# A change to a kernel

A Trainium2 kernel in raw Bass. Each change is traced through the code before it is run; then its result is given, and at the end why.

## The inputs

From the reference program:

~~~python
D_MODEL = 1024
BATCH = 1
SEQ = 512
DEPTH = 2
D_MLSTM = D_MODEL
N_MLSTM_HEADS = 4
MLSTM_HEAD_DIM = D_MLSTM // N_MLSTM_HEADS
D_CONV = D_MODEL
N_CONV_GROUPS = 8
D_MIX = D_MLSTM + D_CONV
D_IN_PROJ = 2 * D_MLSTM + 2 * D_CONV
MLSTM_CONV_K = 4
CONFORMER_CONV_K = 31
CHUNK = 128
D_FF = 4 * D_MODEL
N_ADA = 6
EPS = 1e-6
DEPTH_2 = 1
HEAD_DIM = 64
A_HEADS = 8
A_KV_HEADS = 2
IDX_HEADS = 8
IDX_DIM = 64
TOPK_MAX = 256
B_HEADS = 8
B_KV_HEADS = 2
WINDOW = 128
Q_BLOCK = 128
D_FF_2 = 4 * D_MODEL
ROPE_THETA = 10000.0
RMS_EPS = 1e-6
LN_EPS = 1e-6
A_Q = A_HEADS * HEAD_DIM
A_KV = A_KV_HEADS * HEAD_DIM
IDX_Q = IDX_HEADS * IDX_DIM
B_Q = B_HEADS * HEAD_DIM
B_KV = B_KV_HEADS * HEAD_DIM
SPLIT_SIZES = (A_Q, A_KV, A_KV, IDX_Q, IDX_DIM, IDX_HEADS, B_Q, B_KV, B_KV, D_MODEL, D_MODEL)
D_IN = sum(SPLIT_SIZES)
_drawn_inputs = setup_inputs
def setup_inputs(seed=0):
    out = dict(first_inputs(seed))
    for name, value in second_inputs(seed + 1).items():
        if name != "x":
            out[name + "_2"] = value
    return out
def setup_inputs(seed=0):
    import zlib
    import numpy as np
    out = dict(_drawn_inputs(seed))
    spreads = {}
    factors = {'b_conv_m': 4.332,
     'g_mh': 3.299,
     'b_dw': 3.629,
     'b_cn': 6.398,
     'attn_norm_w_2': 5.682,
     'idx_k_norm_w_2': 8.0,
     'idx_k_norm_b_2': 8.0,
     'sinks_2': 33.28,
     'mlp_norm_w_2': 3.331,
     'final_norm_w_2': 8.011}
    for name, (base, spread) in spreads.items():
        noise = np.random.default_rng([zlib.crc32(name.encode()), seed]).standard_normal(out[name].shape)
        drawn = base * np.exp(spread * noise) if base else spread * noise
        out[name] = __import__('jax').numpy.asarray(drawn.astype(out[name].dtype))
    for name, factor in factors.items():
        out[name] = (out[name] * factor).astype(out[name].dtype)
    return out
~~~

## The kernel

This version passes the check below. Parts that the changes do not touch are left out, as marked.

~~~python
from contextlib import ExitStack
import numpy as np
import concourse.bass as bass
from concourse import mybir
ALU = mybir.AluOpType
ACT = mybir.ActivationFunctionType
F32 = mybir.dt.float32
F32R = mybir.dt.float32r
P = 128
T = 512
D = 1024
NT = D // P
LAYERS = 2
HEADS = 4
# ... lines 15 to 20 stand in the diff
CHAINED = 6
SHARED = 6
SHARES = NT - SHARED
TAP_TILE = 2
TAPS = (CONV_C - 1) * SHARES
TAPS_FROM = 11
RING = 4
KC = 4
# ... lines 29 to 36 left out
FF_TILES = 16
LAYER_TILES = O_FF + FF * FF_TILES
ADA_FIRST, ADA_GLU, ADA_UNITS, ADA_GROUP = 4, 8, 12, 3
FIRST_UNITS = (0, 2, 1, 3)
V_BADA, V_GPREM, V_GPOSTM, V_GPREF, V_GPOSTF, V_BCM, V_GMH, V_BDW, V_GCN, V_BCN = 0, 48, 56, 64, 72, 80, 88, 96, 104, 112
V_WCM, V_WDW = 128, 160
PARAM_DMAS = 15
class Signal:
    def __init__(self, sem, layer=0, group=0):
        self.sem, self.layer, self.group = sem, layer, group
# ... lines 47 to 58 left out
        self.eng, self.sem, self.n, self.loops, self.began = eng, sem, 0, [], []
    def did(self, instruction):
        instruction.then_inc(self.sem, 1)
        self.n += 1
        return self.n
    def wait(self, n=None):
        v = self.n if n is None else n
        for register, per in self.loops:
            v = register * per + v
        self.eng.wait_ge(self.sem, v)
# ... lines 69 to 72 left out
        _, per = self.loops.pop()
# ... lines 74 to 80 left out
        rows, columns = at
# ... lines 82 to 95 left out
    def chunk(self, tiles, finished=()):
        for at, n in finished:
# ... lines 98 to 125 left out
def o_head(h, e):
    return O_HEAD + 4 * h + e
# ... lines 128 to 165 left out
P_SCORES, P_GATE = 6, 9
# ... lines 167 to 204 left out
def program(nc, w, out):
    ctx = ExitStack()
    with ctx:
        def sb(name, shape, dt=F32):
            return ctx.enter_context(nc.sbuf_tensor(name, shape, dt))
        def ps(name):
            return ctx.enter_context(nc.psum_tensor(name, [P, T], F32))
        def sem(name):
            return ctx.enter_context(nc.semaphore(name))
        SLOT = NT * T
        HEAD_ROOM, ROWS_ROOM = 256, 248
        AROW, XROW = T + CONV_C - 1, T + CONV_M - 1
        SA, SB_, SC, SD = 0, SLOT, 2 * SLOT, 3 * SLOT
        SE = SD + NT * AROW
        SF = SE + NT * XROW + ROWS_ROOM
        SG, SH = SF + SLOT, SF + 2 * SLOT
# ... lines 221 to 227 left out
        region_f, region_r = Region(slots_f, starts), Region(slots_r, starts)
        def tile(slot, t, n=T):
            return region_f[:, slot + t * T:slot + t * T + n]
# ... lines 231 to 234 left out
        ring_low = sb("ring_low", [P, RING, KC, CW], F32R)
        ring_high = sb("ring_high", [P, RING, KC, CW], F32R)
        X = sb("X", [P, NT, T])
        ident = sb("ident", [P, P])
        ones = sb("ones", [P, P])
        upper = sb("upper", [P, P])
        param_cols = [sb(f"cols{l}", [P, T]) for l in range(LAYERS)]
        root = sb("root", [P, P])
# ... lines 243 to 248 stand in the diff
        ada_acc = sb("ada_acc", [P, T])
        scale = sb("scale", [P, 4 * NT])
        shift = sb("shift", [P, 2 * NT])
        cact = sb("cact", [P, NT])
        small = sb("small", [P, 64])
        ident_sums = sb("ident_sums", [P, 2 * HEADS])
        one_gain = sb("one_gain", [P, 2, 2, 2])
        zero = small[:, 0:1]
        bgate = small[0:8, 1:2]
        bgate_all = small[:, 1:2]
        eps_col = small[:, 2:3]
# ... lines 260 to 267 stand in the diff
        gate_pick = ident_sums[:]
        PB = [ps(f"product{i}") for i in range(4)]
        PM = [ps(f"side{i}") for i in range(4)]
        rb = PM[2][:]
        rb_out = PM[1][:]
        x_rows = region_f[:, SA:SA + BLK * D].rearrange("p (s d) -> p s d", s=BLK)
# ... lines 274 to 276 left out
        def gated(t, a=0, n=AROW):
            return region_f[:, SD + t * AROW + a:SD + t * AROW + a + n]
        def xm(t, a=0, n=XROW):
            return region_f[:, SE + t * XROW + a:SE + t * XROW + a + n]
        rows = [region_f[:, at:at + T].rearrange("p (r c) -> p r c", r=4) for at in (SH, SC + 7 * T)]
        def ada_raw(slot, b):
            return region_f[:, slot + b * 4 * T:slot + (b + 1) * 4 * T].rearrange("p (k c) -> p k c", k=4)
        FIRST_RAW = [SG, SC, SD, SE, SG, SF, SG, SF]
        vtok = region_f[:, SF:SF + BLK * D].rearrange("p (s c) -> p s c", s=BLK)
        first_rows = [ada_acc[:], sqt[:, 0, :]]
# ... lines 287 to 294 stand in the diff
        prob = region_f[:, SB_ + 4 * T:SB_ + 8 * T].rearrange("p (j c) -> p j c", j=BLK)
        wexp = [tile(SB_, j) for j in range(BLK)]
        dg = [prob[:, 3, 0:P], prob[:, 3, P:2 * P], prob[:, 3, 2 * P:3 * P], prob[:, 2, 0:P]]
        tap = [sqt[:, 0, :], sqt[:, 1, :], va[:, 0, :], va[:, 1, :]]
# ... lines 299 to 333 left out
        per = LAYER_CHUNKS // RING
# ... lines 335 to 338 left out
        head_done = Signal(sem("head_product_done"), 3 * HEADS)
        taken = [Signal(sem(f"product_taken{b}"), LAYER_TILES // 4, FF_TILES // 4) for b in range(4)]
# ... lines 341 to 378 left out
        gates_biased = Signal(sem("gates_biased"), 1)
# ... lines 380 to 402 stand in the diff
        r_small = Signal(sem("token_rstd_ready"))
        croot_ready = Signal(sem("group_root_ready"), 1)
# ... lines 405 to 411 stand in the diff
        hyh_ready = Signal(sem("head_out_high"), 8)
# ... lines 413 to 415 left out
        tap_ready = Signal(sem("tap_product_ready"), TAPS)
        tap_used = Signal(sem("tap_product_added"), TAPS)
# ... lines 418 to 468 left out
        pool_sem = sem("gpsimd_steps")
# ... lines 470 to 482 left out
        def head_square(t):
            return tile(SH, t)
        def prob_sum(hd):
            return tile(SA, 6 + hd % 2)
# ... lines 487 to 496 left out
        def wait(eng, place, signal, n):
            eng.wait_ge(signal.sem, place.value(signal, n))
# ... lines 499 to 507 left out
        def wait_taken(eng, place, o):
            wait(eng, place, taken[o % 4], o // 4 + 2)
        def wait_bank(eng, place, o):
            wait(eng, place, taken[o % 4], o // 4 + 1)
        def bank(o):
            return PB[o % 4]
        block = ctx.enter_context(nc.Block())
        @block.sync
        def _(sp):
# ... lines 517 to 582 left out
            for l in range(LAYERS):
# ... lines 584 to 627 left out
                for p in range(4):
                    load_pair(LAYER, I_OUT + 8 + 2 * p, w_out, 0, p * CW)
                    if l == 0:
                        if p == 0:
                            wait(sp, place, head_done, 3 * HEADS)
# ... lines 633 to 683 left out
        def _(pool):
            pool.memset(ones[:], 1.0).then_inc(pool_sem, 1)
            pool.memset(ident[:], 0.0).then_inc(pool_sem, 1)
# ... lines 687 to 693 stand in the diff
            pool.memset(one_col, 1.0).then_inc(pool_sem, 1)
            pool.affine_select(out=ident[:], in_=ident[:], compare_op=ALU.not_equal, fill=1.0, base=0,
# ... lines 696 to 702 stand in the diff
            pool.sem_inc(ada_summed.sem, 1)
            for b in range(4):
                pool.sem_inc(taken[b].sem, 1)
# ... lines 706 to 724 left out
            class Taps:
                def __init__(self):
                    self.added = 0
                def add(self, place, n):
                    for u in range(self.added, min(self.added + n, TAPS)):
# ... lines 730 to 732 left out
                        else:
                            wait(pool, place, tap_used, u + 1 - SHARES)
                        wait(pool, place, tap_ready, u + 1)
                        pool.tensor_tensor(tile(SC, t), tile(SC, t), tap[u % 4], ALU.add).then_inc(tap_used.sem, 1)
                    self.added = min(self.added + n, TAPS)
            for l in range(LAYERS):
# ... lines 739 to 748 left out
                def add_probs(hd):
                    for j in range(1, BLK):
                        wait(pool, place, p_ready, 4 * hd + j + 1)
                        if j == 1 and hd >= 2:
                            wait(pool, place, head_done, 3 * hd - 3)
# ... lines 754 to 758 left out
                for hd in range(HEADS):
                    add_probs(hd)
                    low_part(place, LAYER, I_OUT + AHEAD + hd)
                    wait(pool, place, sqn_ready, 2 * hd + 2)
                    pool.tensor_tensor(head_square(2 * hd), head_square(2 * hd), head_square(2 * hd + 1),
# ... lines 764 to 766 left out
                    if i >= I_FF - 4:
                        sum_outputs(place, 0, i - (I_FF - 5))
# ... lines 769 to 775 stand in the diff
                        low_part(Place(l, g), LAYER, i)
                for i in range(I_FF + AHEAD, I_FF + FF_CHUNKS):
# ... lines 778 to 782 left out
                for i in range(AHEAD):
# ... lines 784 to 790 stand in the diff
                               pattern=[[1, P]], channel_multiplier=-1).then_inc(masks_ready.sem, 1)
# ... lines 792 to 797 left out
        def _(act):
            steps = Steps(act, act_sem)
            def high_part(place, plan, i):
# ... lines 801 to 805 left out
                act.activation(whole(ring_high[:, s, :, :], n), whole(ring_f[:, s, :, :], n),
                               ACT.Copy).then_inc(high_ready.sem, 1)
# ... lines 808 to 822 left out
            def deviation(place, sums, n, signal, at=0):
                act.activation(root[:, at:at + sums.shape[1]], sums, ACT.Sqrt, bias=eps_col,
                               scale=1.0 / n).then_inc(signal.sem, 1)
            def output_stats(place, b, slot, gain, ready, weights):
                for t in range(NT):
# ... lines 828 to 830 left out
                    act.activation(out_square(b, t), tile(slot, t), ACT.Square).then_inc(y_sq.sem, 1)
                    if t < CHAINED:
                        act.activation(gained_square(b, t), tile(slot, t), ACT.Square, scale=gain(t)).then_inc(yg_sq.sem, 1)
# ... lines 834 to 876 left out
            class Taps:
                def __init__(self):
                    self.made = 0
                def first(self, place):
                    for t in range(TAP_TILE, TAP_TILE + SHARES):
                        wait_taken(act, place, o_glua(t))
                        act.activation(tile(SC, t), gated(t, 0, T), ACT.Identity, bias=cols[:, V_BDW + t:V_BDW + t + 1],
                                       scale=cols[:, V_WDW + t:V_WDW + t + 1]).then_inc(tap_first.sem, 1)
                def make(self, place, n):
                    for u in range(self.made, min(self.made + n, TAPS)):
# ... lines 887 to 889 left out
                        at = V_WDW + k * NT + t
                        act.activation(tap[u % 4], gated(t, k, T), ACT.Identity,
                                       scale=cols[:, at:at + 1]).then_inc(tap_ready.sem, 1)
# ... lines 893 to 908 left out
            for l in range(LAYERS):
                place = Place(l)
                cols = param_cols[l]
# ... lines 912 to 959 left out
                for hd in range(HEADS):
                    taps.make(place, 1)
                    for t in (2 * hd, 2 * hd + 1):
# ... lines 963 to 968 left out
                        act.activation(xm(t, CONV_M - 1, T), bank(o)[:], ACT.Copy).then_inc(taken[o % 4].sem, 1)
                    for t in (2 * hd, 2 * hd + 1):
                        wait(act, place, xc_ready, t + 1)
                        act.activation(tile_r(SG, t), tile(SF, t), ACT.Copy).then_inc(xch_ready.sem, 1)
                for t in range(NT):
# ... lines 974 to 976 left out
                    act.activation(tile(SH, t), bank(o)[:], ACT.Copy).then_inc(taken[o % 4].sem, 1)
                    if t % 2:
                        taps.make(place, 1)
                for hd in range(HEADS):
                    ahead.of(place, I_K + hd // 2)
                    wait_done(act, place, LAYER, O_K + 2 * hd + 1)
                    for t in (2 * hd, 2 * hd + 1):
                        o = O_K + t
                        act.activation(tile(SG, t), bank(o)[:], ACT.Copy).then_inc(taken[o % 4].sem, 1)
                    taps.make(place, 2)
                for j in range(8):
# ... lines 988 to 991 left out
                    for half, signal in ((0, vhalf_ready), (1, taken[o % 4])):
                        hd = 2 * (j % 2) + half
                        at = j // 2 * HEADS + hd
                        act.activation(vtok[:, j // 2, hd * 2 * P:(hd + 1) * 2 * P], bank(o)[:, half * 2 * P:(half + 1) * 2 * P],
                                       ACT.Copy, accum_out=v_sums[:, at:at + 1]).then_inc(signal.sem, 1)
# ... lines 997 to 1003 left out
                steps.did(act.activation(gu, gu, ACT.Exp, scale=-1.0))
                steps.wait()
                act.activation(gu, gu, ACT.Ln, bias=one_col[0:HEADS]).then_inc(lsig_ready.sem, 1)
                def conv_square(t):
                    wait(act, place, cxc_ready, t + 1)
                    act.activation(tile(SD, t), tile(SC, t), ACT.Square).then_inc(csq_ready.sem, 1)
                for t in range(NT):
                    o = O_Z + t
                    ahead.of(place, I_Z + t)
# ... lines 1013 to 1019 stand in the diff
                        for u in {3: range(0, 4), 5: (4, 5)}[t]:
                            conv_square(u)
                taps.make(place, TAPS)
                conv_square(6)
                conv_square(7)
                def decay(h, j):
                    a_col = a_cols[:, j * HEADS + h:j * HEADS + h + 1]
                    if h:
                        wait(act, place, p_ready, 4 * (h - 1) + j + 1)
                    if j == 0:
                        wait(act, place, dg_ready, 4 * h + BLK)
                    if j < BLK - 1:
                        steps.did(act.activation(wexp[j][:, P:T - j * P], PM[0][:, (j + 1) * P:T],
# ... lines 1033 to 1042 stand in the diff
                    act.activation(tile(SA, t), bank(o)[:], ACT.Copy).then_inc(taken[o % 4].sem, 1)
# ... lines 1044 to 1053 stand in the diff
                wait(act, place, cvar, 2)
                deviation(place, PM[2][:, 0:P], P, croot_ready)
                for t in range(NT):
                    wait(act, place, cy_ready, t + 1)
                    act.activation(tile(SC, t), tile(SC, t), ACT.Silu, scale=cols[:, V_GCN + t:V_GCN + t + 1],
# ... lines 1059 to 1086 stand in the diff
                def head_out_high(t):
                    wait(act, place, hy_ready, t + 1)
                    act.activation(tile_r(SF, t), va[:, t % 2, :], ACT.Copy).then_inc(hyh_ready.sem, 1)
# ... lines 1090 to 1107 left out
            def swap(src, dst, signal, quadrants=4):
                for q in range(quadrants):
                    p0, p1 = q * 32, (q ^ 1) * 32
                    act.activation(dst[p0:p0 + 32, :], src[p1:p1 + 32, :], ACT.Copy).then_inc(signal.sem, 1)
# ... lines 1112 to 1122 left out
            act.activation(ik_raw, bank(U_IK)[0:IK, :], ACT.Copy).then_inc(taken[U_IK % 4].sem, 1)
# ... lines 1124 to 1126 left out
            act.activation(ik_tmp, ik_c, ACT.Square).then_inc(ik_squared.sem, 1)
# ... lines 1128 to 1132 left out
            act.activation(ik_rstd, ik_rstd, ACT.Exp, scale=-0.5).then_inc(ik_rstd_ready.sem, 1)
# ... lines 1134 to 1136 left out
            def token_values(k, o):
                ahead.of(place, CHUNK_OF[PAIR_OF[o]])
                wait_done(act, place, SECOND, o)
                act.activation(relu_s[k], bank(o)[:], ACT.Copy).then_inc(taken[o % 4].sem, 1)
            def values_out(k):
                act.wait_ge(vt_done.sem, k + 1)
                act.activation(VT[k], PM[3][:], ACT.Copy).then_inc(vt_ready.sem, 1)
# ... lines 1144 to 1250 left out
            def square_sums(k, s, part, signal):
                at = s % 2 * D // 2 if part.shape[1] < D else 0
# ... lines 1253 to 1258 left out
            def last_rows(ready, weights):
# ... lines 1260 to 1270 left out
                for s in range(BLK):
                    act.activation(out_rows[:, s, 0:T], out_rows[:, s, 0:T], ACT.Identity,
                                   scale=final_inv[:, s:s + 1]).then_inc(out_ready[0].sem, 1)
            mlp_group(Place(LAYERS, FF - 1), SECOND, Ahead(SECOND, J_FF + EARLY), J_FF, U_FF, last_rows, J_FF + FF_CHUNKS)
        @block.vector
        def _(dve):
# ... lines 1277 to 1311 left out
            def inverse_root(v, q, r, y, signal):
                steps.did(dve.reciprocal(y, r))
                steps.wait()
                steps.did(dve.tensor_tensor(q, v, y, ALU.mult))
                steps.wait()
                steps.did(dve.scalar_tensor_tensor(q, q, -0.5, y, ALU.mult, ALU.mult))
                steps.wait()
                dve.scalar_tensor_tensor(y, q, 1.5, y, ALU.add, ALU.mult).then_inc(signal.sem, 1)
            def refine(sums, n, count, signal, found=None):
                r, y = root[:, 0:count], inv_cols[:, 0:count]
                v, q = sums[:, 2 * P:2 * P + count], sums[:, 3 * P:3 * P + count]
                found = sums[:, 0:count] if found is None else found
                steps.did(dve.tensor_scalar(v, found, 1.0 / n, EPS, ALU.mult, ALU.add))
                inverse_root(v, q, r, y, signal)
# ... lines 1326 to 1369 left out
            def boundary(place, b, slot, n, gain, gain_next, move):
                sums, beside = PM[3], PB[2]
# ... lines 1372 to 1375 left out
                def scaled(t):
                    steps.did(dve.tensor_tensor(passing(t), tile(slot, t), rb_out, ALU.mult))
# ... lines 1378 to 1495 left out
            def take_params(place):
                wait(dve, place, cols_done, 1)
                steps.wait()
                src, cols = params_bank(place.layer), param_cols[place.layer]
# ... lines 1500 to 1509 left out
            for l in range(LAYERS):
                place = Place(l)
                md, cols = mod[l], param_cols[l]
# ... lines 1513 to 1564 left out
                def xm_low(*tiles):
                    for t in tiles:
                        o = O_XM + t
                        wait(dve, place, xmh_ready, t + 1)
                        dve.tensor_tensor(tile_r(SH, t), bank(o)[:], tile_r(SG, t).bitcast(F32),
                                          ALU.subtract).then_inc(taken[o % 4].sem, 1)
# ... lines 1571 to 1610 left out
                def bias_gates():
                    wait(dve, place, gates_done, 1)
                    wait(dve, place, vtr_done, 8)
                    dve.tensor_scalar(gate_parts, PM[0][:], bgate_all, None, ALU.add).then_inc(gates_biased.sem, 1)
                def gate_rows():
                    wait(dve, place, gates_biased, 1)
                    wait(dve, place, lsig_ready, 1)
                    steps.did(dve.scalar_tensor_tensor(glf, forget_gates, 0.0, gu, ALU.min, ALU.subtract))
                    steps.wait()
                    steps.did(dve.tensor_tensor_scan(gb, one_row, glf, 0.0, ALU.mult, ALU.add))
                    steps.wait()
                    wait(dve, place, ig_done, 1)
                    steps.did(dve.tensor_tensor(a_row, input_gates, gb, ALU.subtract))
# ... lines 1624 to 1630 stand in the diff
                        dve.scalar_tensor_tensor(tile(SC, t), PM[t % 2][:], -1.0 / P, tile(SC, t), ALU.mult,
                                                 ALU.add).then_inc(cxc_ready.sem, 1)
                def centre_values():
# ... lines 1634 to 1638 left out
                    for s in range(BLK):
                        for hd in range(HEADS):
                            at = s * HEADS + hd
                            v = vtok[:, s, hd * 2 * P:(hd + 1) * 2 * P]
                            dve.tensor_scalar(v, v, v_sums[:, at:at + 1], None, ALU.add).then_inc(vc_ready.sem, 1)
# ... lines 1644 to 1652 left out
                def diagonal(h):
                    wait(dve, place, bc_done, h + 1)
                    for j in range(BLK):
                        a_col = a_cols[:, j * HEADS + h:j * HEADS + h + 1]
                        dve.scalar_tensor_tensor(dg[j], PM[0][:, j * P:(j + 1) * P], a_col, upper[:],
                                                 ALU.add, ALU.add).then_inc(dg_ready.sem, 1)
                def weighted(h, j):
                    wait(dve, place, w_ready, 4 * h + j + 1)
                    wait(dve, place, qk_done, 4 * h + j + 1)
                    if h and j == 0:
# ... lines 1663 to 1686 stand in the diff
                        dve.tensor_tensor(tile(SC, t), tile(SC, t), PB[2 + t % 2][:], ALU.mult).then_inc(cy_ready.sem, 1)
                def conv_low(*tiles):
# ... lines 1689 to 1692 left out
                wait(dve, place, acol_ready, 1)
# ... lines 1694 to 1698 left out
                refine(PM[2], P, P, crn_small)
# ... lines 1700 to 1705 left out
                conv_normed(3)
                diagonal(1)
# ... lines 1708 to 1740 stand in the diff
                                      ALU.subtract).then_inc(hys_ready.sem, 1)
                for t in range(NT):
                    if t >= 2:
                        wait(dve, place, hys_ready, t - 1)
                    dve.tensor_tensor(va[:, t % 2, :], tile(SG, t), PM[t // 2][:], ALU.mult).then_inc(hy_ready.sem, 1)
# ... lines 1746 to 1748 left out
                for t in range(NT):
# ... lines 1750 to 1760 left out
                    dve.tensor_tensor(tile(SA, t), bank(o)[:], tile(SA, t), ALU.add).then_inc(taken[o % 4].sem, 1)
# ... lines 1762 to 1782 left out
                def last_between(n):
                    if l == 0:
                        if n < ADA_GROUP:
                            at = g * (4 * ADA_GROUP) + 4 * n
# ... lines 1787 to 1907 left out
            def block_out(wd):
                par = wd % 2 * 8
                sums = stats[:, 16 + par:24 + par]
# ... lines 1911 to 2033 left out
        def _(pe):
# ... lines 2035 to 2059 left out
            def use_quad(place, plan, i, o, slots, need):
                for k in range(NT):
                    need(k)
                    for m in range(4):
                        c = i + 2 * (k // KC) + m // 2
                        s, kk, at = chunk_slot(c), k % KC, m % 2 * P
# ... lines 2066 to 2085 left out
            def spread(dst, columns):
                for s in range(BLK):
                    ins = pe.matmul(dst[:, s * P:(s + 1) * P], columns[:, s:s + 1].to_broadcast([P, P]), ident[:],
                                    start=True, stop=True)
                return ins
            def quarter_sums(dst, q, r, squares, start, stop):
                return pe.matmul(dst[32 * q:32 * q + 32, 0:P], one_hot[:, 7 - r:39 - r], squares, start=start, stop=stop)
            def quarter_spread(dst, q, r):
                rows_q = slice(32 * q, 32 * q + 32)
                return pe.matmul(dst, row_pick[rows_q, r:r + 1].to_broadcast([32, P]), inv_cols[rows_q, :],
                                 start=True, stop=True)
# ... lines 2097 to 2174 left out
            for l in range(LAYERS):
# ... lines 2176 to 2250 left out
                def conv_mean(t):
                    if TAP_TILE <= t < TAP_TILE + SHARES:
                        wait(pe, place, tap_used, TAPS - SHARES + t - TAP_TILE + 1)
                    else:
                        wait(pe, place, cv_ready, conv_count(t))
                    if t < 2:
                        wait(pe, place, acol_ready, 1)
                    else:
                        wait(pe, place, cxc_ready, t - 1)
                    pe.matmul(PM[t % 2][:], ones[:], tile(SC, t), start=True, stop=True).then_inc(cmean.sem, 1)
                def conv_vars(half):
# ... lines 2262 to 2264 left out
                    for s in range(BLK):
                        for q in range(4):
                            ins = quarter_sums(PM[2], q, BLK * half + s, tile(SD, BLK * half + q)[:, s * P:(s + 1) * P],
# ... lines 2268 to 2270 left out
                wait(pe, place, gates_biased, 1)
                pe.matmul(forget_gates, gate_pick[:, HEADS:2 * HEADS], gate_parts, start=True, stop=True).then_inc(fg_done.sem, 1)
# ... lines 2273 to 2284 stand in the diff
                conv_mean(1)
                gate_product(4)
# ... lines 2287 to 2296 left out
                def stabiliser(hd):
# ... lines 2298 to 2301 left out
                    pe.matmul(PM[0][:], neg_ident[:, hd:hd + 1].to_broadcast([HEADS, P]), max_row,
                              start=True, stop=True).then_inc(bc_done.sem, 1)
                def scores(hd, j):
                    u = 4 * hd + j
                    if u >= 2:
                        wait(pe, place, p_ready, u - 1)
                    else:
                        wait(pe, place, cxc_ready, NT)
                    for e in range(2):
# ... lines 2311 to 2329 stand in the diff
                        ins = pe.matmul(bank(o_head(hd, e))[:, j * P:T],
                                        vtok[:, j, (2 * hd + e) * P:(2 * hd + e + 1) * P],
                                        prob[:, j, j * P:T], start=j == 0, stop=j == BLK - 1)
                        if j == BLK - 1:
                            ins.then_inc(head_done.sem, 1)
# ... lines 2335 to 2356 left out
                wait_bank(pe, place, o_head(0, 0))
                wait_bank(pe, place, o_head(0, 1))
                weighted_values(0, 0)
                scores(0, 2)
                weighted_values(0, 1)
# ... lines 2362 to 2368 stand in the diff
                denominator(0)
# ... lines 2370 to 2374 left out
                for hd in range(1, HEADS):
                    for e in range(2):
                        wait_bank(pe, place, o_head(hd, e))
                    weighted_values(hd, 0)
                    scores(hd, 2)
                    weighted_values(hd, 1)
# ... lines 2381 to 2387 stand in the diff
                    if hd < HEADS - 1:
                        scores(hd + 1, 0)
                        scores(hd + 1, 1)
# ... lines 2391 to 2412 stand in the diff
                for p in range(4):
                    use_half(place, LAYER, I_OUT + 8 + 2 * p, O_OUTH + 2 * p, (SF, SG), 0, y)
                    if l == 0 and p:
                        ada_columns(place, ADA_GLU + p - 1)
                    use_half(place, LAYER, I_OUT + 8 + 2 * p, O_OUTH + 2 * p, (SF, SG), 1, y,
# ... lines 2418 to 2432 left out
                if l == LAYERS - 1:
                    pe.wait_ge(params_2.sem, 16 * 5)
                    pe.transpose(PM[0][:, 0:2 * NT], rows_2, ident[0:2 * NT, 0:2 * NT])
                    pe.matmul(PM[0][:, 2 * NT:3 * NT], ones[0:1, :], sink_row, start=True, stop=True).then_inc(cols_2.sem, 1)
# ... lines 2437 to 2461 left out
            for p, (col, n) in enumerate(PROJ[:P_GATE]):
# ... lines 2463 to 2469 left out
                elif n == CW:
                    for kh in range(2):
                        turn = 4 * (p - P_SCORES) + 2 * kh
# ... lines 2473 to 2652 left out
~~~

## The check

Each version is built for the chip and then run in the instruction-level simulator with its race detector on. The run must end, and the outputs must be finite and agree with the reference within bounds. A version can fail by a data race, a semaphore race, a deadlock, NaN or inf, wrong values, a read of memory that it has not written, or a refusal by the build. The simulator fills memory that was never written with NaN and refuses most reads of bytes that still belong to an earlier tile.

## Change 1, to the kernel above

~~~diff
--- before.py
+++ after.py
@@ -15,6 +15,7 @@
 BLK = T // P
 FF = 4
 EPS = 1e-6
+MOST = 1e18
 DVE_GROUP = 21
 NEG = -1e30
 CONV_M, CONV_C = 4, 31
@@ -243,6 +244,7 @@
         inv_cols = sb("inv_cols", [P, P])
         one_hot = sb("one_hot", [P, 39])
         row_pick = sb("row_pick", [P, 8])
+        floor_rows = sb("floor_rows", [P, P])
         sqt = sb("sqt", [P, 2, T])
         va = sb("va", [P, 2, T])
         mod = [sb(f"mod{l}", [P, 48]) for l in range(LAYERS)]
@@ -260,8 +262,6 @@
         one_col = small[:, 3:4]
         idle = small[:, 4:5]
         a_cols = small[:, 8:24]
-        em_cols = small[:, 24:40]
-        am_cols = small[:, 8:40]
         v_sums = small[:, 40:56]
         x_sums = small[:, 56:60]
         neg_ident = small[0:HEADS, 60:64]
@@ -287,8 +287,8 @@
         def first_columns(k):
             return PM[1][:, 4 * k:4 * k + 4]
         max_row = ada_acc[0:HEADS, :]
-        m_row, a_row, gate_parts, gu, gb = (region_f[0:n, SE + k * T:SE + (k + 1) * T]
-                                             for k, n in ((2, HEADS), (3, HEADS), (4, P), (5, HEADS), (6, HEADS)))
+        a_row, gate_parts, gu, gb = (region_f[0:n, SE + k * T:SE + (k + 1) * T]
+                                     for k, n in ((3, HEADS), (4, P), (5, HEADS), (6, HEADS)))
         input_gates, forget_gates = PM[0][0:HEADS, :], PM[1][0:HEADS, :]
         glf = PM[1][0:HEADS, :]
         one_row = ones[0:HEADS, 0:1].to_broadcast([HEADS, T])
@@ -380,23 +380,18 @@
         fg_done = Signal(sem("forget_rows_done"), 1)
         ig_done = Signal(sem("input_rows_done"), 1)
         lsig_ready = Signal(sem("softplus_ready"), 1)
-        mrow_ready = Signal(sem("stabilizer_rows_ready"), 1)
+        mrow_ready = Signal(sem("stabilizer_rows_ready"), BLK)
         acol_done = Signal(sem("a_columns_done"), 1)
         acol_ready = Signal(sem("a_columns_ready"), 1)
         em_ready = Signal(sem("denominator_floor_ready"), 1)
-        hz_ready = Signal(sem("head_gated"), 8)
         vtr_done = Signal(sem("value_transposes_done"), 8)
         bc_done = Signal(sem("stabilizer_broadcast_done"), HEADS)
         dg_ready = Signal(sem("diagonal_exponent_ready"), 4 * HEADS)
         w_ready = Signal(sem("decay_weights_ready"), 4 * HEADS)
         qk_done = Signal(sem("qk_done"), 4 * HEADS)
         p_ready = Signal(sem("weighted_scores_ready"), 4 * HEADS)
-        floor_spread = Signal(sem("floor_spread"), HEADS)
-        floor_ready = Signal(sem("floor_ready"), HEADS)
-        floor_met = Signal(sem("negative_and_floor"), HEADS)
+        hvar_ready = Signal(sem("head_variance_and_floor"), 1)
         prob_added = Signal(sem("weighted_scores_added"), 3 * HEADS)
-        den_ready = Signal(sem("denominator_ready"), HEADS)
-        rden_ready = Signal(sem("denominator_inverse"), HEADS)
         vhalf_ready = Signal(sem("value_half_ready"), 8)
         vc_ready = Signal(sem("values_centred"), BLK * HEADS)
         root_ready = Signal(sem("root_ready"))
@@ -405,7 +400,7 @@
         crn_small = Signal(sem("group_token_rstd"), 1)
         hroot_ready = Signal(sem("head_root_ready"), 1)
         hrn_small = Signal(sem("head_token_rstd"), 1)
-        hrn_ready = Signal(sem("head_rstd_spread"), HEADS)
+        hrn_ready = Signal(sem("head_rstd_spread"), BLK * HEADS)
         sqn_ready = Signal(sem("head_squares"), 8)
         hm_var = Signal(sem("head_variance_done"), HEADS)
         hy_ready = Signal(sem("head_out_ready"), 8)
@@ -687,7 +682,8 @@
             pool.memset(upper[:], 0.0).then_inc(pool_sem, 1)
             pool.memset(small[:], 0.0).then_inc(pool_sem, 1)
             pool.memset(one_hot[:], 0.0).then_inc(pool_sem, 1)
-            pool.wait_ge(pool_sem, 5)
+            pool.memset(floor_rows[:], 0.0).then_inc(pool_sem, 1)
+            pool.wait_ge(pool_sem, 6)
             pool.memset(one_hot[:, 7:8], 1.0).then_inc(pool_sem, 1)
             pool.memset(one_gain[:], 1.0)
             pool.memset(eps_col, EPS).then_inc(pool_sem, 1)
@@ -696,7 +692,7 @@
                                pattern=[[-1, P]], channel_multiplier=1).then_inc(pool_sem, 1)
             pool.affine_select(out=upper[:], in_=upper[:], compare_op=ALU.is_ge, fill=NEG, base=0,
                                pattern=[[1, P]], channel_multiplier=-1).then_inc(pool_sem, 1)
-            pool.wait_ge(pool_sem, 10)
+            pool.wait_ge(pool_sem, 11)
             pool.sem_inc(consts.sem, 1)
             pool.sem_inc(done.sem, USED_FIRST)
             pool.sem_inc(ada_used.sem, 1)
@@ -769,7 +765,8 @@
                 sum_outputs(place, 0, 5)
                 for i in range(I_FF, I_FF + AHEAD):
                     low_part(place, LAYER, i)
-                wait(pool, place, hz_ready, NT)
+                for e in range(2):
+                    wait_taken(pool, place, o_head(HEADS - 1, e))
                 pool.memset(region_f[:, SE:SE + SLOT], 0.0).then_inc(y_cleared.sem, 1)
                 with pool.Fori(0, FF - 1) as g:
                     for i in range(I_FF + AHEAD, I_FF + AHEAD + FF_CHUNKS):
@@ -784,7 +781,7 @@
                     low_part(following, plan, i)
             place = Place(LAYERS)
             pool.memset(mask_pair, 0.0).then_inc(pool_sem, 1)
-            pool.wait_ge(pool_sem, 11)
+            pool.wait_ge(pool_sem, 12)
             pool.affine_select(out=mask_own, in_=mask_own, compare_op=ALU.is_ge, fill=NEG, base=0,
                                pattern=[[-1, P]], channel_multiplier=1).then_inc(masks_ready.sem, 1)
             pool.affine_select(out=mask_before, in_=mask_before, compare_op=ALU.is_ge, fill=NEG, base=-1,
@@ -1013,7 +1010,7 @@
                     wait_done(act, place, LAYER, o)
                     if t == 2:
                         wait(act, place, acol_done, 1)
-                        act.activation(am_cols, PM[1][:, 0:2 * BLK * HEADS], ACT.Copy).then_inc(acol_ready.sem, 1)
+                        act.activation(a_cols, PM[1][:, 0:BLK * HEADS], ACT.Copy).then_inc(acol_ready.sem, 1)
                     act.activation(tile(SE, t), bank(o)[:], ACT.Sigmoid).then_inc(taken[o % 4].sem, 1)
                     taps.make(place, 4)
                     if t in (3, 5):
@@ -1033,10 +1030,6 @@
                                                  ACT.Exp, bias=a_col))
                         steps.wait()
                     act.activation(wexp[j][:, 0:P], dg[j], ACT.Exp).then_inc(w_ready.sem, 1)
-                def floor_wide(h):
-                    wait(act, place, tap_used, TAPS)
-                    wait(act, place, floor_spread, h + 1)
-                    act.activation(tap[h], PM[1][:], ACT.Copy).then_inc(floor_ready.sem, 1)
                 def conv_share(t):
                     o = o_outa(t)
                     wait_done(act, place, LAYER, o)
@@ -1044,10 +1037,11 @@
                 def head_squares(h):
                     for e in range(2):
                         t = 2 * h + e
-                        wait_taken(act, place, o_head(h, e))
-                        act.activation(head_square(t), tile(SG, t), ACT.Square).then_inc(sqn_ready.sem, 1)
+                        wait(act, place, head_done, 3 * h + e + 1)
+                        act.activation(head_square(t), bank(o_head(h, e))[:], ACT.Square).then_inc(sqn_ready.sem, 1)
                 wait(act, place, acol_ready, 1)
-                act.activation(em_cols, em_cols, ACT.Exp, scale=-1.0).then_inc(em_ready.sem, 1)
+                wait(act, place, mrow_ready, BLK)
+                act.activation(floor_rows[:], floor_rows[:], ACT.Exp, scale=-1.0).then_inc(em_ready.sem, 1)
                 for j in range(BLK):
                     decay(0, j)
                 square_root_next()
@@ -1059,28 +1053,27 @@
                                    bias=cols[:, V_BCN + t:V_BCN + t + 1]).then_inc(ca_ready.sem, 1)
                     if t:
                         conv_high(place, t - 1)
-                    if t == 1:
-                        floor_wide(0)
+                    if t == 5:
+                        head_squares(0)
                 conv_high(place, NT - 1)
                 for h in range(HEADS):
                     ahead.of(place, I_OUT + h)
                     if h == 2:
                         conv_share(0)
                         conv_share(1)
-                    if h:
-                        floor_wide(h)
                     if h < HEADS - 1:
                         for j in range(BLK):
                             decay(h + 1, j)
-                        head_squares(h)
+                        if h:
+                            head_squares(h)
                 square_root_next()
                 conv_share(2)
                 conv_share(3)
                 ahead.of(place, I_OUT + 4)
                 head_squares(3)
                 ahead.of(place, I_OUT + 5)
-                wait(act, place, hm_var, HEADS)
-                deviation(place, PM[3][:, 0:P], 2 * P, hroot_ready)
+                wait(act, place, hvar_ready, 1)
+                act.activation(root[:], PM[3][:, 2 * P:3 * P], ACT.Sqrt).then_inc(hroot_ready.sem, 1)
                 conv_share(4)
                 conv_share(5)
                 ahead.of(place, I_OUT + 6)
@@ -1624,7 +1617,10 @@
                     steps.wait()
                     steps.did(dve.tensor_tensor_scan(max_row, a_row, a_row, 0.0, ALU.max, ALU.max))
                     steps.wait()
-                    dve.tensor_tensor(m_row, gb, max_row, ALU.add).then_inc(mrow_ready.sem, 1)
+                    for s in range(BLK):
+                        block_s = slice(s * P, (s + 1) * P)
+                        dve.tensor_tensor(floor_rows[32 * s:32 * s + HEADS, :], gb[:, block_s], max_row[:, block_s],
+                                          ALU.add).then_inc(mrow_ready.sem, 1)
                 def centre_conv(*tiles):
                     for t in tiles:
                         wait(dve, place, cmean, t + 1)
@@ -1663,24 +1659,25 @@
                         wait(dve, place, head_done, 3 * h)
                     dve.scalar_tensor_tensor(prob[:, j, j * P:T], score_bank(h, j)[:, 0:T - j * P], 1.0 / 16,
                                              wexp[j][:, 0:T - j * P], ALU.mult, ALU.mult).then_inc(p_ready.sem, 1)
-                def floored(h):
-                    wait(dve, place, head_done, 3 * h + 3)
-                    wait(dve, place, floor_ready, h + 1)
-                    dve.scalar_tensor_tensor(tap[h], PM[1][:], -1.0, tap[h], ALU.mult, ALU.max).then_inc(floor_met.sem, 1)
-                    wait(dve, place, floor_met, h + 1)
-                    dve.tensor_tensor(tap[h], PM[1][:], tap[h], ALU.max).then_inc(den_ready.sem, 1)
-                def scaled(h):
-                    wait(dve, place, den_ready, h + 1)
-                    dve.reciprocal(tap[h], tap[h]).then_inc(rden_ready.sem, 1)
-                    wait(dve, place, rden_ready, h + 1)
-                    for e in range(2):
-                        o = o_head(h, e)
-                        dve.tensor_tensor(tile(SG, 2 * h + e), bank(o)[:], tap[h], ALU.mult).then_inc(taken[o % 4].sem, 1)
                 def head_gate(h):
                     for t in (2 * h, 2 * h + 1):
+                        o = o_head(h, t % 2)
                         wait(dve, place, sqn_ready, t + 1)
-                        dve.scalar_tensor_tensor(tile(SG, t), tile(SG, t), cols[:, V_GMH + t:V_GMH + t + 1],
-                                                 tile(SE, t), ALU.mult, ALU.mult).then_inc(hz_ready.sem, 1)
+                        dve.scalar_tensor_tensor(tile(SG, t), bank(o)[:], cols[:, V_GMH + t:V_GMH + t + 1],
+                                                 tile(SE, t), ALU.mult, ALU.mult).then_inc(taken[o % 4].sem, 1)
+                def floor_squares():
+                    wait(dve, place, head_done, 3 * HEADS)
+                    wait(dve, place, em_ready, 1)
+                    met, found = floor_rows[:], PM[1][:, 0:P]
+                    steps.did(dve.scalar_tensor_tensor(met, found, -1.0, met, ALU.mult, ALU.max))
+                    steps.wait()
+                    steps.did(dve.tensor_tensor(met, found, met, ALU.max))
+                    steps.wait()
+                    steps.did(dve.tensor_scalar(met, met, MOST, EPS ** 0.5, ALU.min, ALU.mult))
+                    steps.wait()
+                    steps.did(dve.tensor_tensor(met, met, met, ALU.mult))
+                    steps.wait()
+                    return met
                 def conv_normed(*tiles):
                     for t in tiles:
                         wait(dve, place, crn_ready, t + 1)
@@ -1708,33 +1705,34 @@
                 conv_low(1)
                 conv_normed(4)
                 conv_low(2)
-                floored(0)
                 conv_normed(5)
                 conv_low(3)
                 conv_normed(6, 7)
                 conv_low(4, 5)
-                scaled(0)
                 weighted(1, 0)
                 weighted(1, 1)
                 conv_low(6, 7)
+                head_gate(0)
                 for h in range(1, HEADS):
                     weighted(h, 2)
                     weighted(h, 3)
                     if h < HEADS - 1:
                         diagonal(h + 1)
-                    floored(h)
                     if h < HEADS - 1:
                         weighted(h + 1, 0)
                         weighted(h + 1, 1)
-                    scaled(h)
-                    head_gate(h - 1)
-                head_gate(3)
+                    head_gate(h)
+                met = floor_squares()
+                wait(dve, place, hm_var, HEADS)
+                v, q = (PM[3][:, k * P:(k + 1) * P] for k in (2, 3))
+                dve.scalar_tensor_tensor(v, PM[3][:, 0:P], 1.0 / (2 * P), met, ALU.mult, ALU.add).then_inc(hvar_ready.sem, 1)
                 wait(dve, place, hroot_ready, 1)
                 settled(dve)
                 wait(dve, place, crn_ready, NT)
-                refine(PM[3], 2 * P, P, hrn_small)
-                wait(dve, place, hz_ready, NT)
-                wait(dve, place, hrn_ready, HEADS)
+                inverse_root(v, q, root[:], inv_cols[:], hrn_small)
+                for e in range(2):
+                    wait_taken(dve, place, o_head(HEADS - 1, e))
+                wait(dve, place, hrn_ready, BLK * HEADS)
                 def head_low(t):
                     wait(dve, place, hyh_ready, t + 1)
                     dve.tensor_tensor(tile_r(SG, t), va[:, t % 2, :], tile_r(SF, t).bitcast(F32),
@@ -2273,12 +2271,11 @@
                 pe.matmul(input_gates, gate_pick[:, 0:HEADS], gate_parts, start=True, stop=True).then_inc(ig_done.sem, 1)
                 gate_product(1)
                 gate_product(2)
-                wait(pe, place, mrow_ready, 1)
+                wait(pe, place, mrow_ready, BLK)
                 settled(pe)
                 for s in range(BLK):
-                    for n, row in enumerate((a_row, m_row)):
-                        at = (n * BLK + s) * HEADS
-                        ins = pe.transpose(PM[1][:, at:at + HEADS], row[:, s * P:(s + 1) * P], ident[0:HEADS, 0:HEADS])
+                    ins = pe.transpose(PM[1][:, s * HEADS:(s + 1) * HEADS], a_row[:, s * P:(s + 1) * P],
+                                       ident[0:HEADS, 0:HEADS])
                 ins.then_inc(acol_done.sem, 1)
                 gate_product(3)
                 conv_mean(0)
@@ -2311,19 +2308,13 @@
                         ins = pe.matmul(score_bank(hd, j)[:, 0:T - j * P], tile(SG, 2 * hd + e)[:, j * P:(j + 1) * P],
                                         tile(SH, 2 * hd + e)[:, j * P:T], start=e == 0, stop=e == 1)
                     ins.then_inc(qk_done.sem, 1)
-                def floor_columns(hd):
-                    if hd:
-                        wait(pe, place, den_ready, hd)
-                    else:
-                        wait(pe, place, em_ready, 1)
-                        wait(pe, place, p_ready, 3)
-                    floors = em_cols.rearrange("p (s h) -> p s h", h=HEADS)[:, :, hd]
-                    spread(PM[1], floors).then_inc(floor_spread.sem, 1)
                 def denominator(hd):
-                    wait(pe, place, floor_ready, hd + 1)
-                    pe.matmul(PM[1][:, 0:P], ones[:], prob[:, 0, 0:P], start=True, stop=True)
+                    wait(pe, place, p_ready, 4 * hd + BLK)
                     wait(pe, place, prob_added, 3 * hd + 3)
-                    pe.matmul(PM[1][:, P:T], ones[:], prob_sum(hd)[:, P:T], start=True, stop=True).then_inc(head_done.sem, 1)
+                    for s in range(BLK):
+                        sums = prob[:, 0, 0:P] if s == 0 else prob_sum(hd)[:, s * P:(s + 1) * P]
+                        ins = quarter_sums(PM[1], s, hd, sums, hd == 0, hd == HEADS - 1)
+                    ins.then_inc(head_done.sem, 1)
                 def weighted_values(hd, j):
                     wait(pe, place, p_ready, 4 * hd + j + 1)
                     for e in range(2):
@@ -2362,7 +2353,6 @@
                 scores(0, 3)
                 conv_spreads(0)
                 stabiliser(1)
-                floor_columns(0)
                 weighted_values(0, 2)
                 conv_spreads(2)
                 weighted_values(0, 3)
@@ -2381,7 +2371,6 @@
                     scores(hd, 3)
                     if hd < HEADS - 1:
                         stabiliser(hd + 1)
-                    floor_columns(hd)
                     weighted_values(hd, 2)
                     weighted_values(hd, 3)
                     denominator(hd)
@@ -2391,22 +2380,21 @@
                     conv_product(hd)
                 def head_vars(*heads):
                     wait(pe, place, pair_sums, heads[-1] + 1)
-                    for s in range(BLK):
-                        for hd in heads:
-                            ins = quarter_sums(PM[3], hd, s, head_square(2 * hd)[:, s * P:(s + 1) * P], s == 0, s == BLK - 1)
-                            if s == BLK - 1:
-                                ins.then_inc(hm_var.sem, 1)
+                    for hd in heads:
+                        for s in range(BLK):
+                            ins = quarter_sums(PM[3], s, hd, head_square(2 * hd)[:, s * P:(s + 1) * P], hd == 0, hd == HEADS - 1)
+                        ins.then_inc(hm_var.sem, 1)
                 head_vars(0, 1, 2)
                 conv_product(4)
                 head_vars(3)
                 conv_product(5)
                 wait(pe, place, hrn_small, 1)
-                wait(pe, place, den_ready, HEADS)
-                for s in range(BLK):
-                    for hd in range(HEADS):
-                        ins = quarter_spread(PM[hd][:, s * P:(s + 1) * P], hd, s)
-                        if s == BLK - 1:
-                            ins.then_inc(hrn_ready.sem, 1)
+                for turn in range(HEADS):
+                    if turn:
+                        wait(pe, place, hrn_ready, BLK * turn)
+                    for s in range(BLK):
+                        hd = (s + turn) % HEADS
+                        quarter_spread(PM[hd][:, s * P:(s + 1) * P], s, hd).then_inc(hrn_ready.sem, 1)
                 conv_product(6)
                 conv_product(7)
                 y = Need(lambda k: wait(pe, place, hys_ready, k + 1))
~~~

### Trace

**Step 1, the hunks in order.**
- `MOST = 1e18` is added.
- `floor_rows` [P,P] F32 is added: 512 bytes per partition.
- `em_cols`, `am_cols` and `m_row` go; `a_row` (tile 3), `gate_parts` (4), `gu` (5) and `gb` (6) keep their offsets.
- `mrow_ready` counts BLK per layer, and `hrn_ready` BLK*HEADS. `hz_ready`, the floor signals, `den_ready` and `rden_ready` go; `hvar_ready` comes.
- Pool: one more memset, thresholds 5→6, 10→11, 11→12; the `hz_ready` wait becomes `wait_taken` on head 3.
- ACT: `a_cols` copy of 16 columns; Exp on `floor_rows`; head squares from the product banks; Sqrt from `PM[3][:, 2P:3P]`.
- DVE: four block writes into `floor_rows`; `head_gate` frees the banks; `floor_squares`; new variance sum.
- PE: 4 transposes; denominators by `quarter_sums` into PM[1]; `head_vars` with quadrant s and row hd; `quarter_spread` in turns.

**Step 2, the algebra.** The old form normalised num/den with `EPS`. Multiplying through by den gives num / sqrt(var(num) + EPS·den²). `floor_squares` forms max(|den|, exp(-m)), caps it, multiplies by 0.001 and squares it. `v` is the square sum / 256 plus that, `root` is its Sqrt, and `inverse_root` does y(1.5 - 0.5·v·y²). The gain and gate are linear, so gating the unscaled num is equal. The cap gives 1e15, squared 1e30, which is finite. The new formula agrees with the old.

**Step 3, pool counts.** The memsets of ones, ident, upper, small, one_hot and floor_rows make 6. The one_hot column, eps, one_col and two affine_selects make 11; `one_gain` has no increment. `mask_pair` makes 12. The thresholds agree.

**Step 4, floor_rows.** For s=0..3, DVE writes partitions 0–3, 32–35, 64–67 and 96–99 from `gb` and `max_row`. Are the operands legal? Both inputs start at partition 0; only the output moves quadrant. The Trainium skill's hang rule on the Vector engine concerns two SBUF inputs in different quadrants, which is not the case here. ACT then reads all 128 rows after `wait(act, place, mrow_ready, BLK)`. Who wrote the other 112 rows? The pool memset, so exp(0)=1. In layer 1 those rows hold 1e-6 from layer 0, and exp(-1e-6) is finite too. DVE's wait on `em_ready` precedes its in-place use. The start-up `consts` waits of ACT and DVE are left out.

**Step 5, the rows in SE.** ACT overwrites tile 2 onward with Sigmoid. Could `gb` (tile 6) still be read by the block writes? PE's transposes wait `mrow_ready` BLK, `acol_done` follows, and ACT at t=2 waits `acol_done`. Closed there. The transposes fill columns s*4..s*4+3, matching `a_cols[j*HEADS+h]`.

**Step 6, denominators in PM[1].** For hd=0, s=0..3 each write `PM[1][32s:32s+32, 0:P]` with start. Column 7 of `one_hot` lands on row hd for the slice 7-hd, and the other 31 rows add zero. hd=1,2 accumulate, hd=3 stops. The skill's PSUM page says `first_mm` clears bank × written quadrants, so the four groups are independent. Does another matmul enter PM[1] between heads? `stabiliser` uses PM[0]. `score_bank` is left out; but the old code issued scores(hd+1,0) and (hd+1,1) straight after denominator(hd), before DVE had to have read PM[1], so those banks were elsewhere. Later j of a head wait `p_ready` u-1, the reuse of the bank two scores back. For head 0, `wait(pe, place, p_ready, 4 * hd + BLK)` with value 4 exceeds the old threshold of 3. Nothing printed disturbs the sums.

**Step 7, head banks, first trip.** ACT at t=5 waits `head_done` 1 and 2, given by weighted_values(0,3) for e=0,1. PE reaches that after conv_spreads(0) and (2), which precede what conv_normed(4) and (5) need, so ACT is not awaited in a circle. The squares go to tile(SH,0) and (SH,1): PE's scores(0,3), which read SH, precede weighted_values(0,3), and the skill states matmuls complete in program order. DVE's head_gate(0) waits `sqn_ready` 1, 2, reads the bank after ACT, writes SG 0 and 1 and increments `taken`. ACT and DVE therefore never read one bank together. PE's `wait_bank` for head 1 waits those increments.

**Step 8, is there a cycle in the middle trips?** Head 1: DVE has weighted(1,0) and (1,1), which need decay(1,·) and scores(1,0), (1,1), then conv_low(6,7), head_gate(0). PE passes `wait_bank` and runs scores(1,2) and (1,3); DVE does weighted(1,2), (1,3), then diagonal(2). PE's denominator(1) needs `prob_added` 6. Pool reaches add_probs(1) after `sqn_ready` 2, already given. weighted(2,0) needs `head_done` 6 and decay(2,0), which ACT runs before head_squares(1). That waits `head_done` 5, then head_gate(1) frees the banks for head 2. Pool's `sqn_ready` 4 precedes add_probs(2), needed by weighted(3,0). ACT at h=2 takes conv_share(0), (1) before PE wants conv_product(2). The chain only moves forward.

**Step 9, last trip.** ACT runs conv_share(2), (3), then head_squares(3) on `head_done` 10, 11. head_gate(3) follows; floor_squares waits `head_done` 12, three per head as before. `hm_var` 4 comes from head_vars after `pair_sums`, with no DVE dependence beyond products already done. Then hvar, ACT Sqrt, DVE. No cycle.

**Step 10, PM[3].** head_vars covers all four quadrants, hd=0 starting each, so rows 0–127 of columns 0:P are written. `v` and `q` sit in columns 2P:4P; each DVE op has one PSUM tensor input. ACT reads `v` between `hvar_ready` and `hroot_ready`, when DVE is waiting, so there is no bank collision. Unused rows hold v=1e-6, which has a finite root.

**Step 11, the spreads.** `inv_cols` row 32s+hd matches `quarter_spread(..., s, hd)`. Can different row tiles hit one bank? The skill says that two TensorE writes from different row tiles into one bank collide. In turn 0 the banks are 0,1,2,3 for s=0..3; in turn 1 they are 1,2,3,0, after `hrn_ready` 4; turn 3 waits 12. Every turn uses four distinct banks and waits for the earlier turn's completions, and DVE waits 16. PM[1] and PM[3] were last read by DVE before `hrn_small`, on which PE waits, so the removed `den_ready` wait is covered.

**Step 12, removed waits.** `floor_wide` held `tap_used` TAPS before ACT wrote `tap`. Later DVE writes to `va` follow eight `cmean`, and PE's conv_mean waits `tap_used` for every shared tile, the last at TAPS. Covered. Pool's memset of SE waits both head-3 `taken`, incremented by the gates that read SE; head_gate is their only printed increment there. DVE's own `wait_taken` on both covers SG before the final multiply.

**Step 13, weighing.** No fault is found. The riskiest new access is the row-tiled spread into PM[0..3], closed by `wait(pe, place, hrn_ready, BLK * turn)`; next is the bank shared by ACT and DVE, closed by the `sqn_ready` wait. The unseen score banks and any leftover use of removed names remain a small risk. The forecast is that the version passes.

Verdict before the run: it passes the check (chance of passing: 85 in 100).

### Result

The version passed the check. It also gave the right result on a Trainium2 chip.

## Why change 1 passed

A near version failed with a data race:

~~~text
PsumBankConflict: PSUM bank conflict (core 0): PE WRITE(side1) and the earlier PE WRITE(side1) both use PSUM bank 5, partitions 0-31, and nothing orders them: the earlier instruction is PE instruction #1400 and engine PE is only synchronized with PE instructions through #1374. PSUM collision: two Tensor Engine matmuls from different row tiles (stationary operands at SBUF partitions 32 and 0, tiling mode 32x128) write the same PSUM bank quadrant (partitions 0-127 and 0-127) without ordering. The PE array runs different row tiles of one tiling mode concurrently; on trn2 this is NRT error 1004 (PSUM_COLLISION) at 4 or more fp32 columns per matmul and silently wrong sums at 1-2 columns.
[cut]
~~~

From that version to this one:

~~~diff
--- before.py
+++ after.py
@@ -401,5 +401,5 @@
         hroot_ready = Signal(sem("head_root_ready"), 1)
         hrn_small = Signal(sem("head_token_rstd"), 1)
-        hrn_ready = Signal(sem("head_rstd_spread"), HEADS)
+        hrn_ready = Signal(sem("head_rstd_spread"), BLK * HEADS)
         sqn_ready = Signal(sem("head_squares"), 8)
         hm_var = Signal(sem("head_variance_done"), HEADS)
@@ -1733,5 +1733,5 @@
                 for e in range(2):
                     wait_taken(dve, place, o_head(HEADS - 1, e))
-                wait(dve, place, hrn_ready, HEADS)
+                wait(dve, place, hrn_ready, BLK * HEADS)
                 def head_low(t):
                     wait(dve, place, hyh_ready, t + 1)
@@ -2391,9 +2391,9 @@
                 wait(pe, place, hrn_small, 1)
                 for turn in range(HEADS):
+                    if turn:
+                        wait(pe, place, hrn_ready, BLK * turn)
                     for s in range(BLK):
                         hd = (s + turn) % HEADS
-                        ins = quarter_spread(PM[hd][:, s * P:(s + 1) * P], s, hd)
-                        if turn == HEADS - 1:
-                            ins.then_inc(hrn_ready.sem, 1)
+                        quarter_spread(PM[hd][:, s * P:(s + 1) * P], s, hd).then_inc(hrn_ready.sem, 1)
                 conv_product(6)
                 conv_product(7)
~~~

The riskiest place is the spread of the head roots. `quarter_spread(PM[hd][:, s * P:(s + 1) * P], s, hd)` now takes its stationary and moving rows from quadrant s, so the four matmuls that fill one bank `PM[hd]` come from four different row tiles. The Trainium skill's PSUM page says that different row tiles may not write one bank at the same time and that software must order them.

Two things keep this right. `hd = (s + turn) % HEADS` gives each turn four different banks, and `wait(pe, place, hrn_ready, BLK * turn)` holds a turn until every matmul of the earlier turns has raised `hrn_ready`: 4, 8, then 12.

The near version had the same rotation but neither that wait nor an increment before the last turn. Its message shows the result: two PE writes to side1, which is `PM[1]`, with stationary operands at SBUF partitions 32 and 0 and nothing ordering them. From the loop, the likely pair is s=1 in turn 0 and s=0 in turn 1.

The older code used row quadrant hd for bank `PM[hd]`, one row tile per bank, and needed no such wait.

The trace in hindsight. The forecast was right. Step 11 decided it: it named the row-tile collision, listed banks 0,1,2,3 and then 1,2,3,0, and closed on the per-turn wait, which is what the near version lacked. The near message confirms that the danger was real.

Step 6 is loose: "Nothing printed disturbs the sums" leans on `score_bank`, whose body is left out, and on an inference from the old issue order. The pass settles that doubt for the simulator.

Step 4's start-up `consts` waits and step 9's `pair_sums` order also rested on left-out lines. The counts recounted hold: 6, 11 and 12 on the pool, `head_done` 10, 11 and 12, and 16 for `hrn_ready`.

To carry over. When a change moves a matmul's operands to other SBUF partition quadrants, list the row tile and PSUM bank of each matmul; where two row tiles of one tiling mode write the same bank quadrant, look for a wait on the first's completion or an explicit drain between them.
